# A change to a kernel

A Trainium2 kernel in raw Bass. Each change is traced through the code before it is run; then its result is given, and at the end why.

## The inputs

From the reference program:

~~~python
D_MODEL = 1024
BATCH = 1
SEQ = 512
DEPTH = 1
CHUNK = 64
N_MEM = 256
EPS = 1e-6
NEG_INF = -1e30
N_NORMS = 6
BRANCH_DIM = D_MODEL // 2
N_BRANCH = 3
HEAD_DIM = 64
A_Q_HEADS = BRANCH_DIM // HEAD_DIM
A_KV_HEADS = 2
A_GROUP = A_Q_HEADS // A_KV_HEADS
A_Q_DIM = A_Q_HEADS * HEAD_DIM
A_KV_DIM = A_KV_HEADS * HEAD_DIM
WINDOW = 128
WINDOW_CHUNKS = WINDOW // CHUNK
ATT_BLOCK = 128
SGU_CHUNK = 128
SGU_GROUPS = 4
SGU_DIM = BRANCH_DIM
SGU_GROUP_DIM = SGU_DIM // SGU_GROUPS
POOL_WINDOWS = (2, 4, 8, 16)
POOL_GROUPS = 4
POOL_DIM = BRANCH_DIM
POOL_GROUP_DIM = POOL_DIM // POOL_GROUPS
IN_SIZES = (A_Q_DIM, A_KV_DIM, A_KV_DIM, SGU_DIM, SGU_DIM, POOL_DIM, N_BRANCH * D_MODEL)
IN_DIM = A_Q_DIM + 2 * A_KV_DIM + 2 * SGU_DIM + POOL_DIM + N_BRANCH * D_MODEL
MEM_HEADS = 4
MEM_HEAD_DIM = 128
MEM_DIM = MEM_HEADS * MEM_HEAD_DIM
D_FF = 4 * D_MODEL
MLA_HEADS = 8
MLA_Q_RANK = 384
MLA_KV_RANK = 256
MLA_NOPE_DIM = 64
MLA_ROPE_DIM = 32
MLA_V_DIM = 64
FOX_HEADS = 8
def setup_inputs(seed=0):
    out = dict(first_inputs(seed))
    for name, value in second_inputs(seed + 1).items():
        if name != "x":
            out[name + "_2"] = value
    return out
def setup_inputs(seed=0):
    import zlib
    import numpy as np
    out = dict(_drawn_inputs(seed))
    spreads = {}
    factors = {'attn_sinks': 8.0,
     'b_ada_2': 8.0,
     'norm1_g_2': 8.0,
     'mla_qa_g_2': 8.0,
     'mla_kva_g_2': 8.0,
     'w_uq_2': 4.902,
     'mla_q_g_2': 8.0,
     'mla_k_g_2': 8.0,
     'fox_q_g_2': 8.0,
     'fox_k_g_2': 8.0,
     'b_f_2': 4.184,
     'norm2_g_2': 8.0}
    for name, (base, spread) in spreads.items():
        noise = np.random.default_rng([zlib.crc32(name.encode()), seed]).standard_normal(out[name].shape)
        drawn = base * np.exp(spread * noise) if base else spread * noise
        out[name] = __import__('jax').numpy.asarray(drawn.astype(out[name].dtype))
    for name, factor in factors.items():
        out[name] = (out[name] * factor).astype(out[name].dtype)
    return out
~~~

## The kernel

This version passes the check below. Parts that the changes do not touch are left out, as marked.

~~~python
import math
from contextlib import ExitStack
import numpy as np
import concourse.bass as bass
from concourse import mybir
F32 = mybir.dt.float32
U32 = mybir.dt.uint32
I32 = mybir.dt.int32
ALU = mybir.AluOpType
ACT = mybir.ActivationFunctionType
AX_X = mybir.AxisListType.X
ds = bass.ds
P = 128
SEQ = 512
NT = SEQ // P
D = 1024
KB = D // P
N_MEM = 256
EPS = 1e-6
FAR = 1e30
FF_BLOCKS = 32
CH = 1024
RING = 4
TOPK = 16
HEADS = 8
N_KEYS = 128
# ... lines 27 to 38 stand in the diff
                  ("g_mem", 8), ("pool_scale", 4), ("qa_g", 3), ("kva_g", 2), ("norm1_g", 8)):
    COLS[_name] = slice(_at, _at + _n)
    _at += _n
N_COLS = _at
ROWS = {}
_at = 0
for _name, _n in (("sinks", 8), ("b_f", 8), ("mla_q_g", QK), ("mla_k_g", QK), ("fox_q_g", 64), ("fox_k_g", 64)):
    ROWS[_name] = slice(_at, _at + _n)
    _at += _n
N_ROWS = _at
CST = {"ident": slice(0, 128), "mask_band": slice(128, 384), "mask_causal": slice(384, 896),
       "iota16": slice(896, 912), "inv_freq": slice(912, 928)}
N_CST = 928
# ... lines 52 to 60 left out
class Steps:
    def __init__(self, eng, own):
        self.eng, self.own, self.count, self.loop = eng, own, {}, None
    def value(self, sem):
        n = self.count.get(sem.name, 0)
        if self.loop is not None and sem.name in self.loop[1]:
            reg, per, base = self.loop
            return reg * per[sem.name] + n
        return n
    def tell(self, ins, sem, by=1):
        self.count[sem.name] = self.count.get(sem.name, 0) + by
        ins.then_inc(sem, by)
    def __call__(self, ins, sem=None):
        sem = self.own if sem is None else sem
        self.tell(ins, sem)
        self.eng.wait_ge(sem, self.value(sem))
    def enter(self, reg, per):
        self.loop = (reg, {s.name: k for s, k in per}, dict(self.count))
    def leave(self, iterations):
        _, per, base = self.loop
# ... lines 81 to 102 left out
def build(nc, T, out):
    plan = attention_plan()
    with ExitStack() as ctx:
        def sb(name, shape, dt=F32):
            return ctx.enter_context(nc.sbuf_tensor(name, shape, dt))
        def sem(name):
            return ctx.enter_context(nc.semaphore(name))
        main = sb("main", [P, 4 * 4096 + 20480])
        def region(lo, *shape):
            n = int(np.prod(shape))
            v = main[:, lo:lo + n]
            if len(shape) == 2:
                return v.rearrange("p (a b) -> p a b", a=shape[0])
            if len(shape) == 3:
                return v.rearrange("p (a b c) -> p a b c", a=shape[0], b=shape[1])
            return v
        X0, H0, Z0, S0, A0 = 0, 4096, 8192, 12288, 16384
# ... lines 120 to 136 left out
        vS = region(A0 + 11328, NT, 512)
        memT = region(A0 + 13376, KB, N_MEM)
        gates = region(A0 + 8256, KB, SEQ)
        merged = region(A0 + 12352, KB, SEQ)
        pool_a = region(A0 + 16448, SEQ + POOL_PAD)
        pool_b = region(A0 + 16976, SEQ + POOL_PAD)
        ycT = region(A0 + 17504, 4, SEQ)
        qmT = region(A0 + 8256, 4, SEQ)
        ymT = region(A0 + 10304, 4, SEQ)
        hid = region(A0, FF_BLOCKS, SEQ)
        probs = region(S0, 3, 512)
        probsT = region(S0 + 1536, 2, 512)
        o_tok = region(S0 + 2560, 2, 512)
        qT = region(A0, HEADS, SEQ)
        kT = region(A0 + 4096, HEADS, SEQ)
        k_tok = region(A0, NT, HEADS, QK)
        q_tok = region(H0, NT, HEADS, QK)
        cqT = region(A0 + 4096, 5, SEQ)
        fqT = region(A0 + 8192, 4, SEQ)
        fkT = region(A0 + 10240, 4, SEQ)
        f_row = region(A0 + 12288, HEADS, SEQ)
        v_mla = region(A0 + 16384, NT, 512)
        v_fox = region(A0 + 18432, NT, 512)
        fq_tok = region(Z0, NT, 512)
        fk_tok = region(Z0 + 2048, NT, 512)
# ... lines 162 to 169 stand in the diff
        qpT = region(X0, 2 * HEADS, SEQ)
        ring = sb("ring", [P, RING, CH])
        ada_ring = sb("ada_ring", [P, 2, CH])
        sub_keys = ada_ring[:, :, :].rearrange("p a b -> p (a b)").rearrange("p (k n) -> p k n", n=N_KEYS)
        mod = sb("mod", [P, 6, D])
        scores = [mod[:, 0:2, :].rearrange("p a b -> p (a b)"), ring[:, 0:2, :].rearrange("p a b -> p (a b)")]
        onehot = sb("onehot", [P, 2 * TOPK * TOPK])
        cols = sb("cols", [P, N_COLS])
        rows = sb("rows", [P, N_ROWS])
        cst = sb("cst", [P, N_CST])
        sel = mod[0:HEADS, 1, :]
        ones = sb("ones", [P, P])
        diag = sb("diag", [P, NT, P])
        eps = sb("eps", [P, 1])
        std = sb("std", [P, NT])
        rstd = sb("rstd", [P, NT])
        silu_c = sb("silu_c", [P, KB])
        c_now = sb("c_now", [P, 1])
        mx = sb("mx", [P, 2, HEADS])
        neg_m = sb("neg_m", [P, 2, HEADS])
        row_sum = sb("row_sum", [P, 2, HEADS])
        sink_e = sb("sink_e", [P, 2, HEADS])
        ident = cst[:, CST["ident"]]
        cand = cst[:, CST["mask_band"]]
        small = sb("small", [P, 580])
        def sm(lo, n):
            return small[:, lo:lo + n]
        mod_cols = sm(484, 2 * KB)
        misc_tok = sm(0, 160).rearrange("p (t n) -> p t n", t=NT)
        fl_a = sm(160, 32)
        fl_b = sm(192, 32)
        pos_f = sm(224, 4)
        ang = sm(228, 64)
        turns = sm(292, 64)
        sin_t = sm(356, 64)
        cos_t = sm(420, 64)
        ss_tok = sm(484, 32)
        r_tok = sm(516, 32)
        fq_col = sm(548, 32).rearrange("p (t h) -> p t h", t=NT)
        pos_i = sb("pos_i", [P, NT], I32)
        f_cum = diag[0:HEADS, :, :].rearrange("p a b -> p (a b)")
        f_log = mod[0:HEADS, 0, 0:512]
        psum = [ctx.enter_context(nc.psum_tensor(f"bank{i}", [P, 512], F32)) for i in range(8)]
        names = ("consts_in cols_in rows_in x_in mem_in sgu_in ada_b_in pos_in sub_in sel_in gn2_in "
                 "w_used lin_ready lin_evacuated sq_ready sumsq_ready std_ready diag_ready rbc_ready h_ready mem_ready "
                 "ones_ready acc_zero sig_c x_ready silu_ready v_sq_ready vstd_ready vs_ready wsp_ready yb_ready pooled_ready "
# ... lines 216 to 231 stand in the diff
        best_v = sm(64, TOPK)
        best_i = sb("best_i", [P, TOPK], U32)
# ... lines 234 to 244 stand in the diff
            w = T["w_stream"]
            sp.dma_start(cols[:, :], T["cols"]).then_inc(S["cols_in"], 16)
            for s in range(RING):
                sp.dma_start(ring[:, s, :], w[s]).then_inc(w_landed[s], 16)
            n = N_CHUNKS // RING
            with sp.Fori(1, n) as i:
                for s in range(RING):
                    sp.wait_ge(S["w_used"], i * RING + (s - RING + 1))
                    sp.dma_start(ring[:, s, :], w[ds(i * RING + s, 1)].rearrange("a p n -> p (a n)")).then_inc(w_landed[s], 16)
            for c in range(n * RING, N_CHUNKS):
                sp.wait_ge(S["w_used"], c - RING + 1)
                sp.dma_start(ring[:, c % RING, :], w[c]).then_inc(w_landed[c % RING], 16)
            for t in range(NT):
                sp.wait_ge(S["y_added"], t + 1)
                sp.dma_start(out[t * P:(t + 1) * P, :], x_tok[:, t, :]).then_inc(S["stored"], 16)
            sp.wait_ge(S["stored"], 16 * NT)
        @block.gpsimd
        def _(gp):
            gp.memset(ones[:, :], 1.0).then_inc(S["ones_ready"], 1)
            gp.memset(eps[:, :], EPS).then_inc(S["ones_ready"], 1)
            gp.memset(mod[:, :, :].rearrange("p a b -> p (a b)"), 0.0).then_inc(S["acc_zero"], 1)
            gp.dma_start(memT, T["memT"]).then_inc(S["mem_in"], 16)
            gp.dma_start(inv_cnt, T["inv_cnt"].to_broadcast([P, 4 * SEQ]).rearrange("p (a b) -> p a b", a=4)).then_inc(S["sgu_in"], 16)
            gp.dma_start(region(Z0 + 2048, 1024), T["sgu_rows"].to_broadcast([P, 1024])).then_inc(S["sgu_in"], 16)
            gp.dma_start(w_pool, T["w_pool"]).then_inc(S["sgu_in"], 16)
            gp.dma_start(w_spT, T["w_spT"]).then_inc(S["sgu_in"], 16)
            gp.dma_start(rows[:, :], T["rows"].to_broadcast([P, N_ROWS])).then_inc(S["rows_in"], 16)
            gp.dma_start(pos_i[:, :], T["positions"]).then_inc(S["pos_in"], 16)
            gp.wait_ge(S["acc_zero"], 1)
            gp.dma_start(mod[0:1, :, :].rearrange("p a b -> p (a b)"), T["b_ada"]).then_inc(S["ada_b_in"], 16)
            for p in range(48):
                if p >= 2:
                    gp.wait_ge(S["ada_used"], p - 1)
                k, s = p // 6, p % 6
                gp.dma_start(ada_ring[:, p % 2, :], T["w_ada"][k * P:(k + 1) * P, s * D:(s + 1) * D]).then_inc(ada_landed[p % 2], 16)
            gp.wait_ge(S["ada_used"], 48)
            gp.dma_start(sub_keys, T["sub_keys"]).then_inc(S["sub_in"], 16)
            gp.wait_ge(S["lin_evacuated"], LIN_MOD_COLS)
# ... lines 283 to 311 stand in the diff
            chunk = [0]
            release = [0]
            lin = [0]
            loop = [None]
            mm = pe.matmul
            def mmw(o, lhsT, rhs, **kw):
                ins = pe.matmul(o, lhsT, rhs, **kw)
                if release[0]:
                    ins.then_inc(S["w_used"], release[0])
                    release[0] = 0
                return ins
            def take():
                c = chunk[0]
                chunk[0] += 1
                v = 16 * (c // RING + 1)
                if loop[0] is not None:
# ... lines 328 to 330 left out
            def bank():
                n = lin[0] - 3
                if loop[0] is not None:
                    pe.wait_ge(S["lin_evacuated"], loop[0][0] * loop[0][2] + n)
                elif n > 0:
                    pe.wait_ge(S["lin_evacuated"], n)
                lin[0] += 1
                return psum[(lin[0] - 1) % 4]
            def results(ins, n=1):
                ins.then_inc(S["lin_ready"], n)
# ... lines 341 to 349 left out
            def linear_fm(src, n_chunks, kb=KB, width=SEQ, first_wait=None):
                for c in range(n_chunks):
                    w = take()
                    for m in range(KB // kb):
                        b = bank()
                        for k in range(kb):
                            if first_wait is not None and c == 0 and m == 0:
                                first_wait(k)
                            last = mmw(b[:, 0:width], w[:, (m * kb + k) * P:(m * kb + k + 1) * P], src[:, k, 0:width],
# ... lines 359 to 361 left out
            def linear_tok(src, n_chunks, width, tiles=NT, kb=KB, first_wait=None):
                banks = [bank() for _ in range(tiles)]
                for c in range(n_chunks):
                    w = take()
                    for kk in range(kb // n_chunks):
                        k = c * (kb // n_chunks) + kk
                        if first_wait is not None:
                            first_wait(k)
                        for t in range(tiles):
                            last = mmw(banks[t][:, 0:width], src[:, k, t * P:(t + 1) * P], w[:, kk * width:(kk + 1) * width],
# ... lines 372 to 376 left out
            def norm(nb, tiles=NT, first=0):
                for k in range(nb):
                    sq_seen[0] += 1
                    pe.wait_ge(S["sq_ready"], sq_seen[0])
                    for t in range(tiles):
                        last = mm(psum[6][:, t:t + 1], sqT[:, first + k, t * P:(t + 1) * P], ones[:, 0:1],
                                  start=k == 0 and t == 0, stop=k == nb - 1, skip_group_check=True)
                last.then_inc(S["sumsq_ready"], 1)
                norms[0] += 1
                pe.wait_ge(S["diag_ready"], norms[0])
                mm(psum[7][:, 0:tiles * P], ones[:, :], diag[:, 0:tiles, :], start=True, stop=True).then_inc(S["rbc_ready"], 1)
# ... lines 388 to 390 left out
            def attend(kind, q_of, k_of, v_of):
                units, dv = plan[kind]["units"], plan[kind]["dv"]
                n = len(units)
                pe.wait_ge(S["lin_evacuated"], lin[0])
                tile_end = {}
                for i in range(n + 6):
                    if i < n:
# ... lines 398 to 402 left out
                        mm(psum[3 + u % 3][:, 0:nk], q_of(x), k_of(x, b0 * P, nk), start=True, stop=True).then_inc(S["s_ready"], 1)
                    if 2 <= i <= n + 1:
# ... lines 405 to 409 left out
                        for j in range(len(x["blocks"])):
                            last = pe.transpose(psum[6 + u % 2][:, j * P:(j + 1) * P], probs[:, u % 3, j * P:(j + 1) * P], ident)
                        last.then_inc(S["pt_ready"], 1)
                    if 3 <= i <= n + 2:
# ... lines 414 to 418 left out
                        for j, kb_ in enumerate(x["blocks"]):
                            last = mm(psum[g % 2][:, x["h"] * dv:(x["h"] + 1) * dv], probsT[:, u % 2, j * P:(j + 1) * P],
                                      v_of(x, kb_), start=j == 0, stop=j == len(x["blocks"]) - 1)
                        last.then_inc(S["av_done"], 1)
                        if x["last"]:
                            tile_end[i + 2] = g
                    if i in tile_end:
# ... lines 426 to 429 left out
                        for j in range(4):
                            last = pe.transpose(psum[2][:, j * P:(j + 1) * P], o_tok[:, g % 2, j * P:(j + 1) * P], ident)
                        last.then_inc(S["ot_ready"], 1)
# ... lines 433 to 452 left out
            for g in range(4):
                b = bank()
                for t in range(NT):
                    last = mm(b[:, t * P:(t + 1) * P], vS[:, t, g * P:(g + 1) * P], w_spT[:, g, :], start=True, stop=True)
# ... lines 457 to 462 left out
            for n, y in enumerate((yaT, ybT, ycT)):
# ... lines 464 to 466 left out
                if n == 2:
                    pe.wait_ge(S["lin_evacuated"], lin[0])
# ... lines 469 to 487 left out
            def down():
                for m in range(4):
                    b = bank()
                    for q in range(4):
                        w = take()
                        for k in range(KB):
                            last = mmw(b[:, :], w[:, k * P:(k + 1) * P], hid[:, q * KB + k, :],
# ... lines 495 to 501 left out
            for j in range(2 * KB):
                last = mm(b[:, j:j + 1], mod[:, 0:2, :].rearrange("p a b -> p (a b)")[:, j * P:(j + 1) * P], ones[:, 0:1],
# ... lines 504 to 519 left out
            def linear_latent(first, nb, width):
                ws = []
                for half in range(2):
                    banks = [bank() for _ in range(NT)]
                    for k in range(nb):
                        if half == 0:
                            ws.append(take())
                        for t in range(NT):
                            last = mmw(banks[t][:, 0:width], cqT[:, first + k, t * P:(t + 1) * P],
# ... lines 529 to 535 left out
            for t in range(NT):
                last = pe.transpose(b[0:HEADS, t * P:(t + 1) * P], fl_a[:, t * HEADS:(t + 1) * HEADS], ident)
            results(last)
            for n, src in enumerate((fq_tok, fk_tok)):
                pe.wait_ge(S["tok_ready"], n + 1)
                for j in range(4):
                    b = bank()
                    for t in range(NT):
                        last = pe.transpose(b[:, t * P:(t + 1) * P], src[:, t, j * P:(j + 1) * P], ident)
                    results(last)
            def latent_heads(src):
                for h in range(HEADS):
                    b = bank()
                    for t in range(NT):
                        last = pe.transpose(b[0:QK, t * P:(t + 1) * P], src[:, t, h, :], ident)
# ... lines 551 to 555 left out
            for t in range(NT):
                last = pe.transpose(b[:, t * HEADS:(t + 1) * HEADS], f_cum[:, t * P:(t + 1) * P], ident[0:HEADS, 0:HEADS])
# ... lines 558 to 572 left out
            for t in range(NT):
                for half in range(2):
                    b = bank()
                    for j in range(4):
                        last = pe.transpose(b[:, j * P:(j + 1) * P], xT[:, half * 4 + j, t * P:(t + 1) * P], ident)
                    results(last)
            linear_tok(oT, 4, 512)
            linear_tok(oT, 4, 512)
            for t in range(NT):
                pe.wait_ge(S["h2_ready"], t + 1)
                for half in range(2):
                    b = bank()
                    for j in range(4):
                        last = pe.transpose(b[:, j * P:(j + 1) * P], h2_tok[:, t, (half * 4 + j) * P:(half * 4 + j + 1) * P], ident)
                    results(last)
            pe.wait_ge(S["lin_evacuated"], lin[0])
            pe.wait_ge(S["sub_in"], 16)
            def key_scores(n):
                t, h = n // HEADS, n % HEADS
                if n >= 2:
                    pe.wait_ge(S["sc_copied"], n - 1)
                for p in range(2):
# ... lines 595 to 633 stand in the diff
            lin = [0]
            loop = [None]
            def ready(n=1):
                lin[0] += n
                v = lin[0]
                if loop[0] is not None:
                    v = loop[0][0] * loop[0][1] + v
                ac.wait_ge(S["lin_ready"], v)
                return psum[(lin[0] - 1) % 4]
            def evac(dst, func=ACT.Copy, width=512, rows_=P, src=None, **kw):
                b = ready()
                s = b[0:rows_, 0:width] if src is None else src(b)
                ac.activation(dst, s, func, **kw).then_inc(S["lin_evacuated"], 1)
            def squares(src_of, nb, width=SEQ, wait=None):
                for k in range(nb):
                    if wait is not None:
# ... lines 650 to 652 left out
            def norm_std(width, tiles=NT):
                norms[0] += 1
                ac.wait_ge(S["sumsq_ready"], norms[0])
                ac.activation(std[:, 0:tiles], psum[6][:, 0:tiles], ACT.Sqrt, scale=1.0 / width, bias=eps[:, 0:1])\
                  .then_inc(S["std_ready"], 1)
            ac.dma_start(xT, T["xT"]).then_inc(S["x_in"], 16)
            ac.dma_start(cst[:, :], T["cst"]).then_inc(S["consts_in"], 16)
# ... lines 660 to 675 left out
            ac.activation(std[:, :], rstd[:, :], ACT.Sqrt, scale=1.0 / 512, bias=eps[:, 0:1]).then_inc(S["vstd_ready"], 1)
# ... lines 677 to 685 left out
            def attend(kind, dst):
# ... lines 687 to 689 left out
                for i in range(n + 6):
                    if i < n:
# ... lines 692 to 697 left out
                        ac.activation(probs[:, u % 3, 0:nk], psum[3 + u % 3][:, 0:nk], ACT.Exp, scale=-1.0,
                                      bias=neg_m[:, pr, x["h"]:x["h"] + 1],
                                      accum_out=row_sum[:, pr, x["h"]:x["h"] + 1]).then_inc(S["p_ready"], 1)
                        if kind == "band" and x["last"]:
                            ac.wait_ge(S["sink_arg"], x["t"] + 1)
                            ac.activation(sink_e[:, pr, :], sink_e[:, pr, :], ACT.Exp).then_inc(S["sink_exp"], 1)
                    if 2 <= i <= n + 1:
# ... lines 705 to 710 left out
                        ac.activation(probsT[:, u % 2, 0:nk], psum[6 + u % 2][:, 0:nk], ACT.Copy).then_inc(S["pt_copied"], 1)
                        if x["last"]:
                            tile_end[i + 3] = (x["g"], x["t"])
                    if i in tile_end:
                        g, t = tile_end[i]
                        ac.wait_ge(S["ot_ready"], g + 1)
                        ac.activation(dst[:, 0:4, t * P:(t + 1) * P],
                                      psum[2][:, :].rearrange("p (a b) -> p a b", a=4), ACT.Copy).then_inc(S["ot_copied"], 1)
# ... lines 719 to 738 left out
            def z_evac(k):
                b = ready()
                ac.activation(sqT[:, k, :], b[:, :], ACT.Square).then_inc(S["sq_ready"], 1)
                ac.activation(zT[:, k, :], b[:, :], ACT.Copy).then_inc(S["lin_evacuated"], 1)
# ... lines 743 to 773 left out
            for k in range(5):
                b = ready()
                ac.activation(sqT[:, k, :], b[:, :], ACT.Square).then_inc(S["sq_ready"], 1)
                ac.activation(cqT[:, k, :], b[:, :], ACT.Copy).then_inc(S["lin_evacuated"], 1)
            for t in range(NT):
                evac(misc_tok[:, t, :], width=40)
            def tok(dst):
# ... lines 781 to 788 left out
            def tok_std(n, width):
                ac.wait_ge(S["tok_ss"], n + 1)
                ac.activation(r_tok, ss_tok, ACT.Sqrt, scale=1.0 / width, bias=eps[:, 0:1]).then_inc(S["tok_std"], 1)
# ... lines 792 to 796 left out
            ac.activation(fl_b, fl_b, ACT.Exp, scale=-1.0).then_inc(S["fl_exp"], 1)
            ac.wait_ge(S["fl_exp"], 1)
            ac.activation(fl_b, fl_b, ACT.Ln, bias=ones[:, 0:1]).then_inc(S["fl_exp"], 1)
            ac.wait_ge(S["lin_evacuated"], lin[0])
# ... lines 801 to 812 left out
            ac.wait_ge(S["lin_evacuated"], lin[0])
# ... lines 814 to 819 left out
            ac.wait_ge(S["lin_evacuated"], lin[0])
# ... lines 821 to 827 left out
            evac(sm(548, 32), width=32)
# ... lines 829 to 834 left out
            for t in range(NT):
                for half in range(2):
                    evac(h2_tok[:, t, half * 512:(half + 1) * 512])
            for half in range(2):
                for t in range(NT):
                    evac(x_tok[:, t, half * 512:(half + 1) * 512])
            for t in range(NT):
                ac.wait_ge(S["x2_ready"], NT + t + 1)
                ac.activation(h2_tok[:, t, :], x_tok[:, t, :], ACT.Square, accum_out=std[:, t:t + 1]).then_inc(S["h2_sq"], 1)
                ac.wait_ge(S["h2_sq"], t + 1)
                ac.activation(rstd[:, t:t + 1], std[:, t:t + 1], ACT.Sqrt, scale=1.0 / D, bias=eps[:, 0:1]).then_inc(S["h2_std"], 1)
            for t in range(NT):
                for half in range(2):
                    b = ready()
                    ac.activation(h2T[:, half * 4:half * 4 + 4, t * P:(t + 1) * P],
# ... lines 850 to 896 stand in the diff
            norms = [0]
            def spread(n_tiles=NT):
                norms[0] += 1
                ve.wait_ge(S["std_ready"], norms[0])
                st(ve.reciprocal(rstd[:, 0:n_tiles], std[:, 0:n_tiles]))
                st(ve.tensor_tensor(diag[:, 0:n_tiles, :], ident.unsqueeze(1).to_broadcast([P, n_tiles, P]),
                                    rstd[:, 0:n_tiles].unsqueeze(2).to_broadcast([P, n_tiles, P]), ALU.mult), S["diag_ready"])
                ve.wait_ge(S["rbc_ready"], norms[0])
            def scale_blocks(dst, src, gain, nb, sem_, width=SEQ):
                for k in range(nb):
                    st(ve.scalar_tensor_tensor(dst[:, k, :], src[:, k, :], gain[:, k:k + 1], psum[7][:, 0:width],
                                               ALU.mult, ALU.mult), sem_)
            def residual(gain, evacuated):
                spread()
                ve.wait_ge(S["lin_evacuated"], evacuated)
                for k in range(KB):
                    st(ve.scalar_tensor_tensor(zT[:, k, :], zT[:, k, :], gain[:, k:k + 1], psum[7][:, :], ALU.mult, ALU.mult))
                    st(ve.tensor_tensor(xT[:, k, :], xT[:, k, :], zT[:, k, :], ALU.add), S["x_ready"])
# ... lines 915 to 928 left out
            for t in range(NT):
                ve.wait_ge(S["lin_evacuated"], t + 1)
# ... lines 931 to 936 left out
            for g in range(4):
                ve.wait_ge(S["lin_evacuated"], 4 + g + 1)
# ... lines 939 to 946 left out
            def attend(kind):
# ... lines 948 to 951 left out
                for i in range(n + 5):
                    if i < n:
# ... lines 954 to 960 left out
                        if kind == "band":
                            st(ve.tensor_tensor_reduce(out=s[:, 0:nk], in0=s[:, 0:nk], in1=cst[:, CST["mask_band"]][:, 256 - nk:256],
                                                       scale=1.0, scalar=3.0e38, op0=ALU.add, op1=ALU.min, accum_out=mx[:, pr, h:h + 1]))
# ... lines 964 to 993 left out
            for g in range(4):
                ve.wait_ge(S["lin_evacuated"], 27 + g + 1)
# ... lines 996 to 998 left out
            base = 35
            for n in range(3):
                for k in range(KB):
                    ve.wait_ge(S["lin_evacuated"], base + 16 * n + KB + k + 1)
# ... lines 1003 to 1018 left out
            with ve.Fori(0, 8) as i:
                st.enter(i, ((S["dve_own"], 1), (S["hid_ready"], 4), (S["ada_used"], 6)))
                st(ve.tensor_copy(c_now[:, :], silu_c[:, ds(i, 1)]))
                for s in range(6):
                    if s >= 2:
                        ve.wait_ge(S["lin_evacuated"], i * 4 + (base + s - 1))
# ... lines 1025 to 1033 left out
            ve.wait_ge(S["lin_evacuated"], base - 8)
# ... lines 1035 to 1057 left out
            ve.wait_ge(S["lin_evacuated"], base + 5)
# ... lines 1059 to 1106 left out
            ve.wait_ge(S["lin_evacuated"], base)
# ... lines 1108 to 1117 left out
            for half in range(2):
                hs = slice(half * 512, (half + 1) * 512)
                for t in range(NT):
                    ve.wait_ge(S["lin_evacuated"], base + half * NT + t + 1)
                    st(ve.tensor_tensor(x_tok[:, t, hs], x_tok[:, t, hs], mod[:, 2, hs], ALU.mult))
                    st(ve.tensor_tensor(x_tok[:, t, hs], x_tok[:, t, hs], h2_tok[:, t, hs], ALU.add), S["x2_ready"])
            for t in range(NT):
                ve.wait_ge(S["h2_std"], t + 1)
                st(ve.reciprocal(rstd[:, t:t + 1], rstd[:, t:t + 1]))
                st(ve.scalar_tensor_tensor(h2_tok[:, t, :], x_tok[:, t, :], rstd[:, t:t + 1], mod[:, 4, :], ALU.mult, ALU.mult))
                st(ve.tensor_tensor(h2_tok[:, t, :], h2_tok[:, t, :], mod[:, 3, :], ALU.add), S["h2_ready"])
# ... lines 1129 to 1134 left out
            def route(n):
                t, h = n // HEADS, n % HEADS
                ve.wait_ge(S["sc_copied"], n + 1)
                for p in range(2):
                    k = 2 * h + p
                    top16(scores[t % 2][:, k * P:(k + 1) * P], P, top_v[:, p * TOPK:(p + 1) * TOPK], top_i[:, p * TOPK:(p + 1) * TOPK])
                st(ve.tensor_copy(top_if[:, :], top_i[:, :]))
                c3 = cand.rearrange("p (i j) -> p i j", i=TOPK)
                st(ve.tensor_tensor(c3, top_v[:, 0:TOPK].unsqueeze(2).to_broadcast([P, TOPK, TOPK]),
                                    top_v[:, TOPK:].unsqueeze(1).to_broadcast([P, TOPK, TOPK]), ALU.add))
                top16(cand, 256, best_v[:, :], best_i[:, :])
                st(ve.tensor_scalar(best_hi[:, 0:TOPK], best_i[:, :], 4, None, ALU.logical_shift_right))
                st(ve.tensor_scalar(best_hi[:, TOPK:], best_i[:, :], 15, None, ALU.bitwise_and))
                st(ve.tensor_copy(best_f[:, :], best_hi[:, :]))
                oh = onehot[:, :].rearrange("p (k i) -> p k i", i=TOPK)
                st(ve.tensor_tensor(oh, best_f[:, :].unsqueeze(2).to_broadcast([P, 2 * TOPK, TOPK]),
                                    cst[:, CST["iota16"]].unsqueeze(1).to_broadcast([P, 2 * TOPK, TOPK]), ALU.is_equal))
                for p in range(2):
# ... lines 1153 to 1198 stand in the diff
    blocks = w.reshape(K // P, P, N // P, P).transpose(2, 1, 0, 3)
    blocks = blocks.reshape(N // P, P, K)
    if K <= CH:
        m = CH // K
        return blocks.reshape(N // P // m, m, P, K).transpose(0, 2, 1, 3).reshape(-1, P, CH)
    return blocks.reshape(N // P, P, K // CH, CH).transpose(0, 2, 1, 3).reshape(-1, P, CH)
def _chunks_tok(w, pad=0):
    K, N = w.shape
    per = CH // N
    if pad:
        a = w.reshape(K // P, P, N).transpose(1, 0, 2).reshape(1, P, K // P * N)
        return np.concatenate([a, np.zeros((1, P, CH - a.shape[2]), w.dtype)], axis=2)
    if N * (K // P) < CH or CH % N:
        a = w.reshape(K // P, P, N)
        return np.concatenate([a, np.zeros((K // P, P, CH - N), w.dtype)], axis=2) if N < CH else a
    return w.reshape(K // P // per, per, P, N).transpose(0, 2, 1, 3).reshape(-1, P, CH)
def lay_out(i):
    g = lambda n: np.asarray(i[n])
    x, w_in, w_in2 = g("x")[0], g("w_in")[0], g("w_in_2")
    col = lambda v: v.reshape(-1, P).T
    fm = lambda a: a.T.reshape(-1, P, a.shape[0]).transpose(1, 0, 2)
    q_cols = w_in[:, 0:512].reshape(D, 2, 4, 64).transpose(0, 2, 1, 3).reshape(D, 512)
    wkv = g("w_kv_mem")[0]
    gate = w_in[:, 2304:].reshape(D, 3, D)
# ... lines 1223 to 1265 left out
def kernel(**inputs):
# ... lines 1267 to 1270 left out
    T = {n: nc.dram_tensor("in_" + n, a.shape, mybir.dt.from_np(a.dtype), kind="ExternalInput").ap() for n, a in arrays.items()}
# ... lines 1272 to 1275 left out
~~~

## The check

Each version is built for the chip and then run in the instruction-level simulator with its race detector on. The run must end, and the outputs must be finite and agree with the reference within bounds. A version can fail by a data race, a semaphore race, a deadlock, NaN or inf, wrong values, a read of memory that it has not written, or a refusal by the build. The simulator fills memory that was never written with NaN and refuses most reads of bytes that still belong to an earlier tile.

## Change 1, to the kernel above

~~~diff
--- before.py
+++ after.py
@@ -27,12 +27,15 @@
 QK = 96
 ROPE_HALF = 16
 POOL_PAD = 16
-UG = 4
 ROWS_PER_TILE = HEADS * TOPK
-PER_HEAD = TOPK // UG
-AHEAD = 14
-W_RING = 24
-QUERY_GROUPS = 2 * (HEADS - 1)
+N_ROWS_ALL = NT * ROWS_PER_TILE
+U_BUFS = 8
+V_BUFS = 8
+V_LAG = ROWS_PER_TILE + 8
+CG = 32
+N_CG = P // CG
+def token_of(n):
+    return n // N_CG + CG * (n % N_CG)
 COLS = {}
 _at = 0
 for _name, _n in (("c", 8), ("g0", 8), ("g1", 8), ("g2", 8), ("g3", 8), ("g4", 8), ("g5", 8),
@@ -162,8 +165,9 @@
         sq_tok = region(S0, NT, HEADS * QK)
         rope_tmp = region(S0 + 3072, 1024)
         oT = region(H0, KB, SEQ)
-        u_rows = region(A0, 2 * UG, D)
-        v_rows = region(A0 + 8192, 2 * UG, D)
+        u_rows = region(A0, U_BUFS, D)
+        v_rows = region(A0 + 8192, V_BUFS, D)
+        w_wide = region(Z0, P * CG)
         x_tok = region(A0 + 16384, NT, D)
         h2_tok = region(S0, NT, D)
         h2T = region(Z0, KB, SEQ)
@@ -216,16 +220,20 @@
                  "pads_zero merged_ready hid_ready ada_used mod_ready cqn_ready "
                  "s_ready neg_ready p_ready pt_ready pt_copied av_done o_normed ot_ready ot_copied sink_arg sink_exp "
                  "fl_arg fl_exp fl_ready f_cum_ready trig_arg trig_ready gain_ready tok_sq tok_ss tok_std tok_ready "
-                 "h2_sq h2_std h2_ready x2_ready sc_ready sc_copied top_arg top_exp "
-                 "u_used gl_ready w_ready dg_ready v_used y_ready y_added stored "
+                 "h2_sq h2_std h2_ready x2_ready sc_ready sc_copied routed gate_arg gate_exp wide_zero "
+                 "u_used gl_ready w_ready idx_turned idxT_ready w_turned wide_ready v_used y_added stored "
                  "pe_own act_own dve_own pool_own").split()
         S = {n: sem(n) for n in names}
         w_landed = [sem(f"w_landed{i}") for i in range(RING)]
         ada_landed = [sem(f"ada_landed{i}") for i in range(2)]
-        u_landed = [sem(f"u_landed{i}") for i in range(2 * UG)]
-        v_landed = [sem(f"v_landed{i}") for i in range(2 * UG)]
-        idx = sb("idx", [P, NT, ROWS_PER_TILE], U32)
+        u_landed = [sem(f"u_landed{i}") for i in range(U_BUFS)]
+        v_landed = [sem(f"v_landed{i}") for i in range(V_BUFS)]
+        idx = sb("idx", [P, 2, ROWS_PER_TILE], U32)
         gate_w = sb("gate_w", [P, 2, ROWS_PER_TILE])
+        e_all = diag[:, 0, :]
+        dots = diag[:, 1:3, :]
+        w_tok = diag[:, 3, :]
+        idxT = sb("idxT", [P, 2, P], U32)
         top_v = sm(0, 2 * TOPK)
         top_i = sb("top_i", [P, 2 * TOPK], U32)
         top_if = sm(32, 2 * TOPK)
@@ -234,11 +242,7 @@
         best_hi = sb("best_hi", [P, 2 * TOPK], U32)
         best_f = sm(80, 2 * TOPK)
         e_f = sm(112, 2 * TOPK)
-        gsum = sm(144, 2)
-        dots = sm(146, 2 * UG).rearrange("p (a b) -> p a b", a=2)
-        gl = sm(154, 2 * UG).rearrange("p (a b) -> p a b", a=2)
-        wts = sm(162, W_RING * UG).rearrange("p (a b) -> p a b", a=W_RING)
-        wdiag = diag
+        gsum = sm(144, HEADS)
         block = ctx.enter_context(nc.Block())
         @block.sync
         def _(sp):
@@ -283,29 +287,30 @@
             gp.dma_start(sel, T["sel"]).then_inc(S["sel_in"], 16)
             gp.wait_ge(S["f_cum_ready"], 1)
             gp.dma_start(mod[:, 0, :], T["norm2_g"].to_broadcast([P, D])).then_inc(S["gn2_in"], 16)
-            def gather(rows_buf, table, slot, t, j, landed):
+            def gather(rows_buf, table, slot, at, landed):
                 gp.indirect_dma_start(rows_buf[:, slot, :], None, table,
-                                      bass.IndirectOffsetOnAxis(ap=idx[:, t, j:j + 1], axis=0)).then_inc(landed[slot], 16)
-            n_groups = NT * ROWS_PER_TILE // UG
-            per_tile = ROWS_PER_TILE // UG
-            for g in range(n_groups + AHEAD + 1):
-                if g < n_groups:
-                    t, j0 = g // per_tile, g % per_tile * UG
-                    if g % PER_HEAD == 0:
-                        gp.wait_ge(S["top_arg"], g // PER_HEAD + 1)
-                        if g == 0:
-                            gp.wait_ge(S["x2_ready"], 2 * NT)
-                    for s in range(UG):
-                        if g >= 2:
-                            gp.wait_ge(S["u_used"], UG * (g - 2) + s + 1)
-                        gather(u_rows, T["peer_u"], g % 2 * UG + s, t, j0 + s, u_landed)
-                q = g - (AHEAD + 1)
-                if q >= 0:
-                    t, j0 = q // per_tile, q % per_tile * UG
-                    for s in range(UG):
-                        if q >= 2:
-                            gp.wait_ge(S["v_used"], UG * (q - 2) + s + 1)
-                        gather(v_rows, T["peer_v"], q % 2 * UG + s, t, j0 + s, v_landed)
+                                      bass.IndirectOffsetOnAxis(ap=at, axis=0)).then_inc(landed[slot], 16)
+            def gather_u(n):
+                t, j = n // ROWS_PER_TILE, n % ROWS_PER_TILE
+                if j % TOPK == 0:
+                    gp.wait_ge(S["routed"], n // TOPK + 1)
+                if n == 0:
+                    gp.wait_ge(S["x2_ready"], 2 * NT)
+                if n >= U_BUFS:
+                    gp.wait_ge(S["u_used"], n - U_BUFS + 1)
+                gather(u_rows, T["peer_u"], n % U_BUFS, idx[:, t % 2, j:j + 1], u_landed)
+            def gather_v(n):
+                t, tok = n // P, token_of(n % P)
+                if n % P == 0:
+                    gp.wait_ge(S["idxT_ready"], t + 1)
+                if n >= V_BUFS:
+                    gp.wait_ge(S["v_used"], n // N_CG - V_BUFS // N_CG + 1)
+                gather(v_rows, T["peer_v"], n % V_BUFS, idxT[:, t % 2, tok:tok + 1], v_landed)
+            for n in range(N_ROWS_ALL + V_LAG):
+                if n < N_ROWS_ALL:
+                    gather_u(n)
+                if n >= V_LAG:
+                    gather_v(n - V_LAG)
         @block.tensor
         def _(pe):
             st = Steps(pe, S["pe_own"])
@@ -595,39 +600,49 @@
                     last = mm(psum[4 + n % 2][:, p * P:(p + 1) * P], qpT[:, 2 * h + p, t * P:(t + 1) * P],
                               sub_keys[:, 2 * h + p, :], start=True, stop=True)
                 last.then_inc(S["sc_ready"], 1)
-            def group(t, reg, q, first=False, last_group=False):
-                y = [psum[(6, 0)[t % 2] + half] for half in range(2)]
-                for s in range(UG):
-                    n = t * per_tile + q
-                    v = 16 * (n // 2 + 1)
-                    dg = n * UG + s + 1
-                    if reg is not None:
-                        v = reg * 16 + v
-                        dg = reg * (2 * UG) + dg
-                    pe.wait_ge(v_landed[q % 2 * UG + s], v)
-                    pe.wait_ge(S["dg_ready"], dg)
-                    for half in range(2):
-                        ins = mm(y[half][:, :], wdiag[:, s, :], v_rows[:, q % 2 * UG + s, half * 512:(half + 1) * 512],
-                                 start=first and s == 0, stop=last_group and s == UG - 1)
-                    ins.then_inc(S["v_used"], 1)
-            per_tile = ROWS_PER_TILE // UG
+            def turn_idx(t):
+                pe.wait_ge(S["routed"], HEADS * (t + 1))
+                if t >= 1:
+                    pe.wait_ge(S["idxT_ready"], t)
+                pe.transpose(psum[2][:, 0:P], e_all, ident).then_inc(S["idx_turned"], 1)
+            def turn_w(t):
+                pe.wait_ge(S["w_ready"], t + 1)
+                if t >= 1:
+                    pe.wait_ge(S["wide_ready"], t)
+                pe.transpose(psum[3][:, 0:P], w_tok, ident).then_inc(S["w_turned"], 1)
+            def combine(t, q):
+                for s in range(N_CG):
+                    n = t * P + q * N_CG + s
+                    pe.wait_ge(v_landed[n % V_BUFS], 16 * (n // V_BUFS + 1))
+                for half in range(2):
+                    for g in range(N_CG):
+                        n = t * P + q * N_CG + g
+                        at = CG * token_of(n % P) + CG - 1 - q
+                        last = mm(psum[(6, 0)[t % 2] + half][g * CG:(g + 1) * CG, :], w_wide[:, at:at + CG],
+                                  v_rows[:, n % V_BUFS, half * 512:(half + 1) * 512],
+                                  start=q == 0, stop=q == CG - 1, skip_group_check=True)
+                last.then_inc(S["v_used"], 1)
             for h in range(HEADS):
                 linear_fm(h2T, 2)
                 pe.wait_ge(S["lin_evacuated"], lin[0])
                 key_scores(h)
-            for t in range(NT):
-                if t + 1 < NT:
+            for h in range(HEADS):
+                key_scores(HEADS + h)
+            def next_keys(t):
+                turn_idx(t)
+                if t + 2 < NT:
                     for h in range(HEADS):
-                        key_scores(HEADS * (t + 1) + h)
+                        key_scores(HEADS * (t + 2) + h)
+            next_keys(0)
+            for t in range(NT):
+                turn_w(t)
+                pe.wait_ge(S["wide_ready"], t + 1)
                 if t >= 2:
                     pe.wait_ge(S["y_added"], t - 1)
-                group(t, None, 0, first=True)
-                group(t, None, 1)
-                with pe.Fori(0, per_tile // 2 - 2) as i:
-                    group(t, i, 2)
-                    group(t, i, 3)
-                group(t, None, per_tile - 2)
-                group(t, None, per_tile - 1, last_group=True)
+                for q in range(CG):
+                    if q == CG - 12 and t + 1 < NT:
+                        next_keys(t + 1)
+                    combine(t, q)
         @block.scalar
         def _(ac):
             st = Steps(ac, S["act_own"])
@@ -850,47 +865,36 @@
                                   b[:, :].rearrange("p (a b) -> p a b", a=4), ACT.Copy).then_inc(S["lin_evacuated"], 1)
             def key_scores(n):
                 if n % HEADS == 0 and n >= 2 * HEADS:
-                    ac.wait_ge(S["top_arg"], n - HEADS)
+                    ac.wait_ge(S["routed"], n - HEADS)
                 h = n % HEADS
                 ac.wait_ge(S["sc_ready"], n + 1)
                 ac.activation(scores[n // HEADS % 2][:, 2 * h * P:2 * (h + 1) * P], psum[4 + n % 2][:, 0:2 * P], ACT.Copy)\
                   .then_inc(S["sc_copied"], 1)
-            def gate_exp(n):
-                ac.wait_ge(S["top_arg"], n + 1)
-                t, h = n // HEADS, n % HEADS
-                g = gate_w[:, t % 2, h * TOPK:(h + 1) * TOPK]
-                ac.activation(g, g, ACT.Exp, accum_out=gsum[:, n % 2:n % 2 + 1]).then_inc(S["top_exp"], 1)
-            n_groups = NT * ROWS_PER_TILE // UG
-            per_tile = ROWS_PER_TILE // UG
-            def group(n):
-                if n < n_groups:
-                    ac.wait_ge(S["u_used"], UG * (n + 1))
-                    if n >= 2:
-                        ac.wait_ge(S["w_ready"], n - 1)
-                    ac.activation(gl[:, n % 2, :], dots[:, n % 2, :], ACT.Gelu_apprx_tanh).then_inc(S["gl_ready"], 1)
-                    if n % PER_HEAD == 2 and n // PER_HEAD + 2 < NT * HEADS:
-                        gate_exp(n // PER_HEAD + 2)
-                m = n - AHEAD
-                if m >= 0:
-                    ac.wait_ge(S["w_ready"], m + 1)
-                    for s in range(UG):
-                        if m >= 1:
-                            ac.wait_ge(S["v_used"], UG * (m - 1) + s + 1)
-                        ac.activation(wdiag[:, s, :], ident, ACT.Copy, scale=wts[:, m % W_RING, s:s + 1]).then_inc(S["dg_ready"], 1)
+            def weights(t):
+                ac.wait_ge(S["u_used"], ROWS_PER_TILE * (t + 1))
+                ac.activation(dots[:, t % 2, :], dots[:, t % 2, :], ACT.Gelu_apprx_tanh).then_inc(S["gl_ready"], 1)
+                ac.wait_ge(S["w_turned"], t + 1)
+                if t == 0:
+                    ac.wait_ge(S["wide_zero"], 1)
+                else:
+                    ac.wait_ge(S["v_used"], CG * t)
+                ac.activation(w_wide[:, CG - 1::CG], psum[3][:, 0:P], ACT.Copy).then_inc(S["wide_ready"], 1)
+            def gate_exp(t):
+                ac.wait_ge(S["gate_arg"], t + 1)
+                g = gate_w[:, t % 2, :]
+                ac.activation(g, g, ACT.Exp).then_inc(S["gate_exp"], 1)
             for h in range(HEADS):
                 for p in range(2):
                     evac(qpT[:, 2 * h + p, :])
                 key_scores(h)
-                if h < 2:
-                    gate_exp(h)
-                if h >= 1:
-                    group(2 * h - 2)
-                    group(2 * h - 1)
-            for n in range(QUERY_GROUPS, n_groups + AHEAD):
-                if n % per_tile == AHEAD and n // per_tile + 1 < NT:
+            for h in range(HEADS):
+                key_scores(HEADS + h)
+            for t in range(NT):
+                gate_exp(t)
+                if t + 2 < NT:
                     for h in range(HEADS):
-                        key_scores(HEADS * (n // per_tile + 1) + h)
-                group(n)
+                        key_scores(HEADS * (t + 2) + h)
+                weights(t)
         @block.vector
         def _(ve):
             st = Steps(ve, S["dve_own"])
@@ -1153,46 +1157,59 @@
                     o = oh[:, p * TOPK:(p + 1) * TOPK, :]
                     st(ve.tensor_tensor(o, o, top_if[:, p * TOPK:(p + 1) * TOPK].unsqueeze(1).to_broadcast([P, TOPK, TOPK]), ALU.mult))
                 st(ve.reduce_sum(e_f[:, :], oh, axis=AX_X))
-                st(ve.scalar_tensor_tensor(e_f[:, 0:TOPK], e_f[:, 0:TOPK], float(N_KEYS), e_f[:, TOPK:], ALU.mult, ALU.add))
-                st(ve.tensor_copy(idx[:, t, h * TOPK:(h + 1) * TOPK], e_f[:, 0:TOPK]))
-                st(ve.tensor_scalar(gate_w[:, t % 2, h * TOPK:(h + 1) * TOPK], best_v[:, :], best_v[:, 0:1], None, ALU.subtract), S["top_arg"])
-                ve.wait_ge(S["top_exp"], n + 1)
-                st(ve.reciprocal(gsum[:, n % 2:n % 2 + 1], gsum[:, n % 2:n % 2 + 1]))
-                g = gate_w[:, t % 2, h * TOPK:(h + 1) * TOPK]
-                st(ve.tensor_scalar(g, g, gsum[:, n % 2:n % 2 + 1], None, ALU.mult))
-            route(0)
-            route(1)
-            per_tile = ROWS_PER_TILE // UG
-            def weigh(n):
-                t, q = n // per_tile, n % per_tile
-                ve.wait_ge(S["gl_ready"], n + 1)
-                if n >= W_RING:
-                    ve.wait_ge(S["dg_ready"], UG * (n - W_RING + 1))
-                st(ve.tensor_tensor(wts[:, n % W_RING, :], gl[:, n % 2, :], gate_w[:, t % 2, q * UG:(q + 1) * UG], ALU.mult), S["w_ready"])
+                hs = slice(h * TOPK, (h + 1) * TOPK)
+                if h == 0 and t >= 1:
+                    ve.wait_ge(S["idx_turned"], t)
+                st(ve.scalar_tensor_tensor(e_all[:, hs], e_f[:, 0:TOPK], float(N_KEYS), e_f[:, TOPK:], ALU.mult, ALU.add))
+                st(ve.tensor_scalar(gate_w[:, t % 2, hs], best_v[:, :], best_v[:, 0:1], None, ALU.subtract),
+                   S["gate_arg"] if h == HEADS - 1 else None)
+                st(ve.tensor_copy(idx[:, t % 2, hs], e_all[:, hs]), S["routed"])
+            def turned_idx(t):
+                ve.wait_ge(S["idx_turned"], t + 1)
+                st(ve.tensor_copy(idxT[:, t % 2, :], psum[2][:, 0:P]), S["idxT_ready"])
+            def dot(n):
+                t, j = n // ROWS_PER_TILE, n % ROWS_PER_TILE
+                ve.wait_ge(u_landed[n % U_BUFS], 16 * (n // U_BUFS + 1))
+                st(ve.tensor_tensor_reduce(out=u_rows[:, n % U_BUFS, :], in0=u_rows[:, n % U_BUFS, :], in1=h2_tok[:, t, :], scale=1.0,
+                                           scalar=0.0, op0=ALU.mult, op1=ALU.add, accum_out=dots[:, t % 2, j:j + 1]), S["u_used"])
+            def normalise(t):
+                ve.wait_ge(S["gate_exp"], t + 1)
+                g3 = gate_w[:, t % 2, :].rearrange("p (h k) -> p h k", h=HEADS)
+                st(ve.reduce_sum(gsum[:, :], g3, axis=AX_X))
+                st(ve.reciprocal(gsum[:, :], gsum[:, :]))
+                st(ve.tensor_tensor(g3, g3, gsum[:, :].unsqueeze(2).to_broadcast([P, HEADS, TOPK]), ALU.mult))
+            def weigh(t):
+                ve.wait_ge(S["gl_ready"], t + 1)
+                if t >= 1:
+                    ve.wait_ge(S["w_turned"], t)
+                st(ve.tensor_tensor(w_tok, dots[:, t % 2, :], gate_w[:, t % 2, :], ALU.mult), S["w_ready"])
             def finish(t):
-                ve.wait_ge(S["v_used"], ROWS_PER_TILE * (t + 1))
+                ve.wait_ge(S["v_used"], CG * (t + 1))
                 for half in range(2):
                     hs = slice(half * 512, (half + 1) * 512)
                     st(ve.tensor_tensor(h2_tok[:, t, hs], psum[(6, 0)[t % 2] + half][:, :], mod[:, 5, hs], ALU.mult))
                     st(ve.tensor_tensor(x_tok[:, t, hs], x_tok[:, t, hs], h2_tok[:, t, hs], ALU.add),
                        S["y_added"] if half else None)
-            for t in range(NT):
-                for q in range(per_tile):
-                    n = t * per_tile + q
-                    for s in range(UG):
-                        slot = n % 2 * UG + s
-                        ve.wait_ge(u_landed[slot], 16 * (n // 2 + 1))
-                        if n >= 2 and s == 0:
-                            ve.wait_ge(S["gl_ready"], n - 1)
-                        st(ve.tensor_tensor_reduce(out=u_rows[:, slot, :], in0=u_rows[:, slot, :], in1=h2_tok[:, t, :], scale=1.0,
-                                                   scalar=0.0, op0=ALU.mult, op1=ALU.add, accum_out=dots[:, n % 2, s:s + 1]), S["u_used"])
-                    if n >= 1:
-                        weigh(n - 1)
-                    if n % PER_HEAD == 2 and n // PER_HEAD + 2 < NT * HEADS:
-                        route(n // PER_HEAD + 2)
-                    if t >= 1 and q == AHEAD + 6:
-                        finish(t - 1)
-            weigh(NT * per_tile - 1)
+            route(0)
+            route(1)
+            for n in range(N_ROWS_ALL):
+                t, j = n // ROWS_PER_TILE, n % ROWS_PER_TILE
+                dot(n)
+                if j == 1 and t >= 1:
+                    weigh(t - 1)
+                if n == 100:
+                    ve.wait_ge(S["lin_evacuated"], base + 32)
+                    st(ve.memset(w_wide[:, :], 0.0), S["wide_zero"])
+                if j % TOPK == 8 and n // TOPK + 2 < NT * HEADS:
+                    route(n // TOPK + 2)
+                if j == 6 * TOPK - 1:
+                    turned_idx(t)
+                if j == 7 * TOPK:
+                    normalise(t)
+                if t >= 2 and j == 24:
+                    finish(t - 2)
+            weigh(NT - 1)
+            finish(NT - 2)
             finish(NT - 1)
 def _chunks_fm(w, kb=KB):
     K, N = w.shape
~~~

### Trace

1. Hunks in order.
   - Constants: `U_BUFS`, `V_BUFS` = 8, `V_LAG` = 136, `CG` = 32, `N_CG` = 4, and `token_of`.
   - Regions: `u_rows` and `v_rows` stay 8 slots each; `w_wide` is new at Z0, 4096 columns.
   - Names: eight semaphores in, four out. `idx` becomes [P,2,128]; `idxT` is new; `e_all`, `dots`, `w_tok` alias `diag`; `gsum` takes 8 columns.
   - GpSimd: `gather_u`, `gather_v`. PE: `turn_idx` (bank 2), `turn_w` (bank 3), `combine` (banks 6,7 or 0,1). ScalarE: `gate_exp`, `weights`. VectorE: `route`, `turned_idx`, `dot`, `normalise`, `weigh`, `finish`, and the memset.

2. Space. `idx` falls from 2048 to 1024 bytes per partition, and `idxT` adds 1024, so the sum is unchanged. `gsum` covers small columns 144..151, after `e_f` at 112..143. Four more semaphores net is small growth.

3. Does `w_wide` land on live data? Z0..Z0+4096 is `h2T`. `linear_fm(h2T, 2)` reads it, two results per head. VectorE runs `ve.wait_ge(S["lin_evacuated"], base + 32)` before the memset. From `base`, the printed results are 8 for `x_tok`, 8 for `h2T` transposes and 16 for queries: 32 exactly. Lines 1129 to 1134 are left out, so that `base` keeps its value there is not visible. The wait covers the last reader of `h2T`, and its writers precede those reads.

4. Is the selection algebra right? ScalarE writes columns 31+32k with the weights of token k. For q=0, g=0: token 0, at=31, slice 31..62, nonzero only at 31, output row 0. For q=12, g=2: token 76, at=2432+19=2451, slice 2451..2482; column 2463 sits at offset 12, so the row is 64+12=76. The neighbours 2431 and 2495 lie outside. For q=31, g=3: token 127, at=4064, end 4096, offset 31. Each `v_rows` partition j holds the row for (j, token), and bank 3 holds `w_tok` turned to [j, token]. The sum over j is the required one.

5. Do four groups in one bank clear each other? Output partitions start at 0, 32, 64, 96, legal column positions by the Trainium skill on TensorE. Its PSUM page limits a `first_mm` clear to the bank and the quadrants written. `start=q == 0` therefore clears each quadrant once, before any accumulation in it. All four use the full row range, so the different-row-tile collision does not arise. The inserted `next_keys` touches only banks 2, 4 and 5.

6. V slots. `gather_v(8)` waits for `v_used` >= 2-2+1=1, which is combine 0, the reader of slot 0. `gather_v(511)` waits for 127-2+1=126, meaning combines 0..125; slot 7 was last read by n=503 in combine 125. PE waits `16 * (n // 8 + 1)`: 16 for n=0, 1024 for n=511, and each slot has only one gather in flight.

7. U slots. `gather_u(8)` waits for `u_used` >= 1. `gather_u(511)` waits for 504, and row 503 is the 504th dot. Head readiness is `routed` >= n//16+1, attached to the `idx` copy, the last instruction of `route`.

8. Are the halved index buffers overwritten early? Route of tile 2 head 0 (n=16) runs at dot 14·16+8=232. All of tile 0 was consumed after `u_landed` by dot 127, so those gathers have finished reading `idx`. `turned_idx(2)` runs after dot 256+95 and overwrites `idxT` half 0. `finish(0)` at dot 280 already waited for `v_used` >= 32, which needs every tile 0 gather landed. Tile 3 follows `finish(1)` alike.

9. `e_all`: route head 0 of tile 1 waits for `idx_turned` >= 1 before its first write. Bank 2: `turn_idx(t)` waits for `idxT_ready` >= t. Bank 3: `turn_w(t)` waits for `wide_ready` >= t. `w_tok`: `weigh(t)` waits for `w_turned` >= t. The first use of banks 0 to 3 follows `pe.wait_ge(S["lin_evacuated"], lin[0])`.

10. `dots` and `gate_w`. Dot 256 rewrites half 0; `weigh(0)` read it at dot 129, after `gl_ready`. Route(16) rewrites `gate_w` half 0 at dot 232, also later. `gate_arg` is carried by head 7; earlier head writes were closed by the `Steps` wait on their own semaphores. `normalise(t)` at j=112 follows route head 7 at j=88 and waits for `gate_exp`.

11. `w_wide` reuse: ScalarE waits for `v_used` >= 32t before rewriting the 128 columns, so tile t-1's combines have ended. At t=0 it waits for `wide_zero`. PE waits for `wide_ready` >= t+1. Zero columns are never overwritten, being outside the stride.

12. Can PE stop at q=20 for ever? During combine(0,·), `next_keys(1)` needs `routed` 16, given at dot 216. With PE stopped, `v_used`=20; `gather_v(88)` needs 21 and blocks at loop 224. There, `gather_u(224)` has been issued first. Dots to 216 are therefore supplied, and route(15) runs. It needs `sc_copied` 16, made before the tile loop. `turned_idx(1)` at dot 223 needs `idx_turned` 2; PE needs combines 0..19, whose rows to 79 are issued at loop 215. The cycle opens.

13. Tile boundary. `weigh(0)` at dot 129 needs `gl_ready` 1, after 128 dots. ScalarE reaches it past `gate_exp(0)` and scores 16..23, whose PE side ran in `next_keys(0)`. GpSimd reaches loop 136 and needs `idxT_ready` 1, from dot 95. At loop 144 it needs combine 0, whose rows were issued by loop 139. For tile 1, combine(0,31) needs rows issued at loop 263, needing `u_used` 256; `weigh(1)` at dot 257 then frees `turn_w(1)`. Combine(2,0) needs `y_added` 1 from `finish(0)` at dot 280, which waits only for combine(0,31). After dot 511, `weigh(3)` precedes `finish(2)`, and combine(2,·) does not need `w_turned` 4; GpSimd continues to loop 647.

14. Score buffers. ScalarE's copy for n=16 waits for `routed` 8, so tile 0 has been read; n=24 waits for 16. Tile 1 scores write `ring` slots 0 and 1. `sc_ready` comes from a PE matmul after all `linear_fm`, and matmuls complete in program order. No weight read remains.

15. `diag` aliases. PE's earlier reads of `f_cum` and the norm `diag` precede results that VectorE waits for through `lin_evacuated`. Each column of `e_all`, `dots` and `w_tok` is written before its reader's wait is met. Indices up to 16383 are exact in fp32. The index and weight transposes have 128 written rows.

16. No certain or schedule-dependent fault emerges. The riskiest new access is the `w_wide` memset over `h2T`, closed by `ve.wait_ge(S["lin_evacuated"], base + 32)`. What remains open is the unseen `base`, and how the builder treats the four interleaved column groups. The forecast is that the version passes.

Verdict before the run: it passes the check (chance of passing: 86 in 100).

### Result

The version passed the check. It also gave the right result on a Trainium2 chip.

## Why change 1 passed

A near version deadlocked:

~~~text
DeadlockException: Deadlock detected!
simulate(): machine quiescent with 11 timeline(s) still parked — deadlock:
  Core 0: DVE waits for an instruction of its own.
  The program has branches, so an instruction said to be still to come may never run.
  Core 0: DVE is stuck at I-13219 (TensorScalarPtr, kernel.py:1164): w_ready (Sem172) is 0 and must be >= 1. DVE I-13363 (TensorTensor, kernel.py:1186) would add 1, but comes 111 instructions after this wait, on the same engine; 3 more instructions would add to it.
[cut]
~~~

From that version to this one:

~~~diff
--- before.py
+++ after.py
@@ -1161,5 +1161,4 @@
                 if h == 0 and t >= 1:
                     ve.wait_ge(S["idx_turned"], t)
-                    ve.wait_ge(S["w_ready"], t)
                 st(ve.scalar_tensor_tensor(e_all[:, hs], e_f[:, 0:TOPK], float(N_KEYS), e_f[:, TOPK:], ALU.mult, ALU.add))
                 st(ve.tensor_scalar(gate_w[:, t % 2, hs], best_v[:, :], best_v[:, 0:1], None, ALU.subtract),
~~~

The tightest place is `route(8)`, the first head of tile 1. It runs at dot 104, inside tile 0, because of `if j % TOPK == 8 and n // TOPK + 2 < NT * HEADS`. `weigh(0)` runs only at dot 129.

The near version adds `ve.wait_ge(S["w_ready"], t)` to that route. VectorE then waits for 1 on a semaphore that only its own later `weigh(0)` raises. The message says this: `w_ready` is 0, must be >= 1, and the next increment comes 111 instructions later on the same engine.

The rule comes from the message, with the Trainium skill's strict FIFO for VectorE: a wait cannot be met by an increment queued behind it.

Here only `ve.wait_ge(S["idx_turned"], t)` remains. It can be met: `route(7)` at dot 88 brings `routed` to 8, PE's `turn_idx(0)` follows, and `turned_idx(0)` at dot 95 has already waited for the same value.

The removed wait guarded nothing. `e_all` is `diag[:, 0, :]` and `w_tok` is `diag[:, 3, :]`. Tile 1 writes the other half of `gate_w`. Half 0 is rewritten by `route(16)` at dot 232, after `weigh(0)`, whose `st` waits for its completion.

The trace in hindsight. The forecast was right. Steps 9, 10 and 13 carry it: the `e_all` guard, `weigh(0)` at dot 129 before `route(16)` at dot 232, and `idxT_ready` 1 from dot 95. The recounted dots, slots, columns and semaphore values agree with the code. Step 9 names the `idx_turned` wait of tile 1 but does not place it at dot 104, where the near version hangs; the facts of step 13 show that it can be met. Step 3 rested on a left-out part for `base`. The pass shows no race or wrong value there, and the right result on the chip agrees. Both runs also bear out the four interleaved column groups of step 5, left open in step 16.

To carry over. When one in-order engine prepares the next tile before it finishes the current one, place each wait and its increment on that engine's own sequence: a wait at dot 104 cannot be met by its own increment at dot 129. Check also whether the bytes guarded are shared at all, since double-buffered halves may need no such wait.
